# A change to a kernel

A Trainium2 kernel in raw Bass. Each change is traced through the code before it is run; then its result is given, and at the end why.

## The inputs

From the reference program:

~~~python
D_MODEL = 1024
BATCH = 1
SEQ = 128
DEPTH = 1
DEC_BATCH = 1
DEC_SEQ = 512
PAST_LEN = 128
F32 = jnp.float32
GRID_W = 64
D_MIX = 512
A_HEADS = 8
A_HD = 64
A_LORA_W = 64
A_LORA_A = 64
A_LORA_G = 128
B_HEADS = 8
B_HD = 64
WIN_R = 8
WIN_C = 16
C_GROUP = 16
C_GROUPS = D_MIX // C_GROUP
C_STATE = 64
N_EXPERTS = 64
TOP_K = 8
N_GROUPS = 8
TOPK_GROUPS = 4
D_EXPERT = 128
D_SHARED = 128
ROUTED_SCALE = 2.5
LN_EPS = 1e-5
GN_EPS = 64e-5
NEG = -1e30
Q_BLOCK = 128
DN_ALPHA = (2 * DEPTH) ** 0.25
DN_BETA = (8 * DEPTH) ** -0.25
A_COLS = 3 * D_MIX + 2 * A_LORA_W + 2 * A_LORA_A + A_LORA_G
IN_COLS = A_COLS + 3 * D_MIX + D_MIX + 3 * D_MODEL
kernel_name = 'hybrid_rwkv7_natten_s5_moe_diffusion_step'
~~~

## The kernel

This version passes the check below. Parts that the changes do not touch are left out, as marked.

~~~python
# ... lines 1 to 3 stand in the diff
from concourse import mybir
from concourse.alu_op_type import AluOpType as ALU
F32 = mybir.dt.float32
F32R = mybir.dt.float32r
I32 = mybir.dt.int32
U32 = mybir.dt.uint32
ACT = mybir.ActivationFunctionType
AX = mybir.AxisListType
ds = bass.ds
P = 128
D = 1024
KT = D // P
TS, TP = 512, 128
N = TS + TP
NT = N // P
MIX = 512
MT = MIX // P
HEADS, HD = 8, 64
ACOLS = 3 * MIX + 2 * 64 + 2 * 64 + 128
RT = ACOLS // P
QCOL, KCOL, VCOL, UCOL, GCOL = ACOLS, ACOLS + MIX, ACOLS + 2 * MIX, ACOLS + 3 * MIX, ACOLS + 4 * MIX
GRID_W, WIN_C, WIN_R = 64, 16, 8
GRID_H = TS // GRID_W
NDR, NDC = 2 * WIN_R - 1, 2 * WIN_C - 1
# ... lines 28 to 30 left out
E_N, E_F, TOPK = 64, 128, 8
EGROUPS, TOPG = 8, 4
# ... lines 33 to 41 left out
class Chain:
    def __init__(self, eng, sem, base=0):
        self.eng, self.sem, self.base, self.n = eng, sem, base, 0
    def __call__(self, ins):
        self.n += 1
        ins.then_inc(self.sem, 1)
        self.eng.wait_ge(self.sem, self.base + self.n)
class Mem:
    pass
def sems(nc, m, names):
    new = [nc.alloc_semaphore(name) for name in names.split()]
    m.phase_sems += new
    return new
def clear_sems(nc, m):
    nc.clear_and_free_semaphores(m.phase_sems)
    m.phase_sems = []
    nc.all_engine_barrier()
# ... lines 59 to 63 left out
G_N, G_CH, G_ST = 32, 16, 64
GP = G_N // 2
CH = 8
# ... lines 67 to 92 left out
def s5_cmul(eng, link, out_re, out_im, xr, xi, yr, yi, t, negate_im=False):
# ... lines 94 to 106 left out
def front_phase(nc, m, a):
    with ExitStack() as ctx:
        def sb(name, shape, dt=F32):
            return ctx.enter_context(nc.sbuf_tensor(name, shape, dt))
        def pb(name, shape):
            return ctx.enter_context(nc.psum_tensor(name, shape, F32))
# ... lines 113 to 123 left out
        ps_s, ps_p = pb("ps_s", [P, 2, 512]), pb("ps_p", [P, 2, 512])
# ... lines 125 to 128 left out
        def s5b(name, shape):
            return s5c.enter_context(nc.sbuf_tensor(name, shape, F32))
# ... lines 131 to 144 left out
        early = yc[:].rearrange("p k n -> p (k n)")
# ... lines 146 to 162 left out
        part = sb("ad_part", [P, 2, 2, 2 * P])
# ... lines 164 to 211 left out
        with nc.Block() as block:
# ... lines 213 to 311 left out
            def _(pool):
# ... lines 313 to 357 left out
                first, second = table(0), table(1)
# ... lines 359 to 377 left out
            def _(pe):
# ... lines 379 to 418 left out
                def local(i, d, j4):
# ... lines 420 to 422 left out
                    for j in range(4):
                        jj = 4 * j4 + j
                        for c in range(2):
                            for e in range(2):
                                pr = slice(e * G_ST, (e + 1) * G_ST)
# ... lines 428 to 440 left out
                def lora_mm(n):
                    kind, f, d = lora(n)
                    wt, tile = (w2, LW_T) if kind == 0 else (a2, LA_T)
                    pr = slice(d * HD, (d + 1) * HD)
# ... lines 445 to 662 left out
            def _(dve):
# ... lines 664 to 749 left out
                first, second = table(0), table(1)
# ... lines 751 to 875 left out
def s5_scan(nc, m, a):
    NSL = 2 * NC
    with ExitStack() as ctx:
        def sb(name, shape):
            return ctx.enter_context(nc.sbuf_tensor(name, shape, F32))
# ... lines 881 to 884 left out
        vt = sb("s5_vta", [P, 2, 2, GP, CH, G_CH])
# ... lines 886 to 890 left out
        def pb(name, shape):
            return ctx.enter_context(nc.psum_tensor(name, shape, F32))
# ... lines 893 to 896 left out
        ps_g = pb("ps_5g", [P, 2, 512])
# ... lines 898 to 902 left out
        gs = sb("s5_gs", [P, 2, N])
# ... lines 904 to 909 left out
            def _(sp):
                for c in range(2):
                    for d in range(2):
                        sp.dma_start(atT[:, c, d].rearrange("p j q -> p (j q)"), m.at_dram[c, d]).then_inc(at_land[2 * c + d], 16)
                for t in range(GATE_RING):
                    gate_weights(nc, m, a, sp, t)
                sp.dma_start(tt_sb[:].rearrange("p g q -> p (g q)"), m.tt_dram).then_inc(m.s_lt, 16)
                for c in range(2):
                    for d in range(2):
                        sp.dma_start(vt[:, c, d].rearrange("p j t h -> p (j t h)"), m.vt_dram[c, d]).then_inc(m.s_lt, 16)
                for t in range(GT_S5):
                    sp.wait_ge(m.g5_mm, t + 1)
                    gate_weights(nc, m, a, sp, t + GATE_RING)
                    sp.wait_ge(m.g5_sg, t + 1)
                    sp.dma_start(m.g_dram[t], gs[:, t % 2]).then_inc(g5_out[t % 2], 16)
                for b in range(2):
                    sp.wait_ge(g5_out[b], 16 * (GT_S5 // 2))
# ... lines 927 to 1020 left out
        with nc.Block() as block:
            @block.sync
            def _(sp):
                sp.dma_start(glu_w, a["s5_w_glu"].rearrange("(k p) n -> p k n", p=P)).then_inc(m.s_glu_w, 16)
                for f in range(MT):
                    sp.wait_ge(m.s_yc5, f + 1)
                    sp.dma_start(m.y_dram[2, :, f], yc[:, f]).then_inc(m.s_sp5, 16)
            @block.gpsimd
            def _(pool):
                pool.wait_ge(m.s_fin_sb, 1)
                pool.dma_start(a["new_s5_re"].rearrange("d (j e) p -> (d j) (e p)", e=2), finT[0:32, :]).then_inc(m.s_out5, 16)
                pool.dma_start(a["new_s5_im"].rearrange("d (j e) p -> (d j) (e p)", e=2), finT[32:64, :]).then_inc(m.s_out5, 16)
                pool.wait_ge(m.s_out5, 32)
            @block.tensor
            def _(pe):
                nc.tensor.transpose(ps_g[0:G_ST, 0, 0:P], fin[:].rearrange("p c d j -> p (c d j)"), m.ident[:]).then_inc(m.s_fin_mm, 1)
                pe.wait_ge(m.s_lt, 80)
                def outputs(j4):
# ... lines 1039 to 1045 left out
                    for j in range(4):
                        for d in range(2):
                            for c in range(2):
                                for e in range(2):
                                    pr = slice(e * G_ST, (e + 1) * G_ST)
# ... lines 1051 to 1055 left out
                def turned(f):
                    pe.wait_ge(m.s_y5_sb, f + 1)
                    pe.wait_ge(m.s_wt_sb, f + 1)
                    if f:
                        pe.wait_ge(m.s_f5_sb, 2 * f)
                    for t in range(CH):
                        last = nc.tensor.transpose(ps_u[:, t // 4, t % 4, 0:NC], ut[0:NC, f, t * P:(t + 1) * P],
                                                   m.ident[0:NC, 0:NC])
                    last.then_inc(m.s_f5_mm, 1)
# ... lines 1065 to 1084 left out
            def _(dve):
                V = nc.vector
                dve.wait_ge(m.s_fin_mm, 1)
                V.tensor_copy(finT, ps_g[0:G_ST, 0, 0:P]).then_inc(m.s_fin_sb, 1)
# ... lines 1089 to 1109 left out
            def _(act):
                def evict(j4):
                    act.wait_ge(m.s_y5_mm, 2 * j4 + 2)
                    nc.scalar.activation(by_token(j4, 1), y_out(j4, 1), ACT.Identity).then_inc(m.s_wt_sb, 1)
# ... lines 1114 to 1129 left out
GT = 3 * D // P
RF_PAD = 7552
GT_S5 = 8
GATE_RING = 3
def gate_weights(nc, m, a, eng, t):
    eng.dma_start(m.g_w[:, t % GATE_RING], a["w_in_t"][:, :, GCOL + t * P:GCOL + (t + 1) * P]).then_inc(m.g_land[t % GATE_RING], 16)
FILL_START = "GGGGAGGGGA"
FILL_GRAM, FILL_LAST, FILL_TURNED, FILL_MID, FILL_LEVEL = "GA", "G", "AG", "GA", "A"
FILL_RHS, FILL_SOLVE, FILL_STATE, FILL_NEXT = "G", "G", "GA", "GA"
def rwkv_phase(nc, m, a):
    with ExitStack() as ctx:
        def sb(name, shape):
            return ctx.enter_context(nc.sbuf_tensor(name, shape, F32))
        m.vt = m.yc[:].rearrange("p k n -> p (k n)").rearrange("p (t c) -> p t c", t=NT)
        m.yo = sb("yo", [P, NT, MIX])
        m.lg = sb("lg", [P, N])
# ... lines 1146 to 1152 stand in the diff
    def __call__(self, pattern):
        for x in pattern:
            next(self.turn[x], None)
    def rest(self):
        self("AG" * (2 * NT))
def gate_lane(nc, m, a, ctx):
    hT, w, land, WR = m.hT, m.g_w, m.g_land, GATE_RING
    gs = ctx.enter_context(nc.sbuf_tensor("gt_s", [P, 2, N], F32))
    ps_s = ctx.enter_context(nc.psum_tensor("ps_gs", [P, 512], F32))
    ps_p = ctx.enter_context(nc.psum_tensor("ps_gp", [P, 512], F32))
    m.b_mm, m.b_sg, m.b_o0, m.b_o1 = sems(nc, m, "b_mm b_sg b_o0 b_o1")
# ... lines 1164 to 1168 left out
    def store(eng, t):
        eng.wait_ge(m.b_sg, t - GT_S5 + 1)
        eng.dma_start(m.g_dram[t], gs[:, t % 2]).then_inc(out[t % 2], 16)
# ... lines 1172 to 1183 left out
    def pe_lane(pe):
        for t in range(GT_S5, GT):
            pe.wait_ge(land[t % WR], 16 * (t // WR + 1))
# ... lines 1187 to 1195 left out
    def act_lane(act):
        for t in range(GT_S5, GT):
# ... lines 1198 to 1203 left out
            nc.scalar.activation(gs[:, t % 2, TS:N], ps_p[:, 0:TP], ACT.Sigmoid).then_inc(m.b_sg, 1)
# ... lines 1205 to 1209 left out
        last = mm(out[b], l[:, b], r, start=start, stop=stop)
    return last
def attention_lane(nc, m, a, ctx):
# ... lines 1213 to 1215 left out
    def sb(name, shape):
        return ctx.enter_context(nc.sbuf_tensor(name, shape, F32))
# ... lines 1218 to 1229 left out
    rpb_dram = nc.dram_tensor("rpb_dram", [HEADS * NDR, 127], F32)
    (m.n_ck, m.n_cv, m.n_rpb, m.n_rp0, m.n_rp, m.n_rpw, m.n_rev, m.n_lo, m.n_msk, m.n_tlo, m.n_thi, m.n_in0, m.n_in1,
     m.n_ck_mm, m.n_ckT, m.n_sc, m.n_lk, m.n_st, m.n_ex, m.n_tr, m.n_pA, m.n_pD, m.n_pv, m.n_o, m.n_rc, m.n_yt, m.n_yz,
     m.n_w0, m.n_w1) = sems(
        nc, m, "n_ck n_cv n_rpb n_rp0 n_rp n_rpw n_rev n_lo n_msk n_tlo n_thi n_in0 n_in1 n_ck_mm n_ckT n_sc n_lk n_st n_ex "
        "n_tr n_pA n_pD n_pv n_o n_rc n_yt n_yz n_w0 n_w1")
    land, wrote = [m.n_in0, m.n_in1], [m.n_w0, m.n_w1]
# ... lines 1237 to 1240 left out
    def pair_in(eng, q):
# ... lines 1242 to 1244 left out
        eng.dma_start(zq[:, b], m.z_dram[q]).then_inc(land[b], 16)
        eng.dma_start(zk[:, b], m.z_dram[MT + q]).then_inc(land[b], 16)
        eng.dma_start(zv[:, b], m.zv_dram[:, :, q * P:(q + 1) * P].rearrange("t p c -> p t c")).then_inc(land[b], 16)
    def sp_lane(sp):
# ... lines 1249 to 1252 left out
        for h in heads():
            for o in range(HSLOTS):
# ... lines 1255 to 1257 left out
                if h + 1 < HEADS:
                    if o == 4:
# ... lines 1260 to 1262 left out
                        src = bass.AP(rpb_dram, (h + 1) * NDR * 127, [[1, GRID_W], [127, NDR], [1, GRID_W]])
# ... lines 1264 to 1358 left out
        V = nc.vector
# ... lines 1360 to 1401 left out
    def act_lane(act):
        A = nc.scalar.activation
# ... lines 1404 to 1410 left out
        for h in range(HEADS):
            for i in range(NT):
# ... lines 1413 to 1423 left out
                if i < QT:
# ... lines 1425 to 1427 left out
                    A(pT[:, 0:TS], ps_x[:], ACT.Identity).then_inc(m.n_pA, 1)
# ... lines 1429 to 1431 left out
def rwkv_units(nc, m, a):
    STEPS = TS // P
    UNITS = 2 * (STEPS + 1)
    LJ = LEVELS - 1
    with ExitStack() as ctx:
        def sb(name, shape):
            return ctx.enter_context(nc.sbuf_tensor(name, shape, F32))
# ... lines 1439 to 1458 left out
        (m.c_vt, m.c_sg, m.c_ab, m.c_in, m.c_one, m.c_cs, m.c_d, m.c_ex, m.c_stage, m.c_gr, m.c_L, m.c_gd, m.c_y1, m.c_xd, m.c_x1, m.c_lj, m.c_g,
         m.c_gsb, m.c_yg, m.c_xg, m.c_yup, m.c_xup, m.c_kb_mm, m.c_kb, m.c_bo_mm, m.c_bo, m.c_stz, m.c_sts, m.c_rh_mm,
         m.c_rh, m.c_u_mm, m.c_un, m.c_y_mm, m.c_y, m.c_s_mm, m.c_s, m.c_st, m.c_sum, m.c_mu, m.c_yc, m.c_sq, m.c_sqs,
         m.c_var, m.c_pow, m.c_nrm, m.c_gn) = sems(
# ... lines 1463 to 1478 left out
        with nc.Block() as block:
            @block.sync
            def _(sp):
# ... lines 1482 to 1492 left out
                sp.wait_ge(m.s_sp5, 16 * MT)
                sp.dma_start(m.vt[:], m.vtok_dram.rearrange("t p c -> p t c")).then_inc(m.c_vt, 16)
                sp.dma_start(m.lg[:], m.lg_dram).then_inc(m.c_vt, 16)
                for n in range(UNITS):
                    fill(FILL_GRAM + FILL_LAST + FILL_TURNED + 5 * FILL_MID + 4 * FILL_LEVEL)
                    if n + 2 < UNITS:
                        load(n + 2)
                    if n == 1:
                        sp.dma_start(m.g2w[:], a["rwkv_g2"]).then_inc(m.f_w, 16)
                        sp.dma_start(m.gng[:], a["rwkv_gn_g"].partition_broadcast(P)).then_inc(m.f_gn, 16)
# ... lines 1503 to 1508 stand in the diff
                fill = Lane(t_pe(pe), g_pe(pe))
                fill(FILL_START)
                for n in range(UNITS):
                    d = n % 2
                    pe.wait_ge(m.c_ab, n + 1)
                    r_, a_, k_, b_ = rh[:, d], ah[:, d], kh[:], bh[:]
                    rows, cols = coupling(d)
                    if n:
                        pe.wait_ge(m.c_un, n)
                        pe.wait_ge(m.c_s, n)
# ... lines 1519 to 1562 left out
                    for j in range(LJ):
# ... lines 1564 to 1595 left out
                        for g in range(2):
# ... lines 1597 to 1606 left out
                            for q in range(MT):
                                if j == LJ - 1:
                                    yg = mm(bank[g][cols, q, 0:HD], xi[rows, g, q, :], gg[rows, g, q, :], start=True, stop=True)
                                else:
                                    for own, other in ((half[0], half[1]), (half[1], half[0])):
                                        yg = mm(bank[g][own, q, 0:HD], xi[other, g, q, :], gg[other, g, q, :], start=True, stop=True)
                                    for b in half:
                                        xg = mm(bank[2 + g][b, q, 0:HD], gg[b, g, q, :], xi[b, g, q, :], start=True, stop=True)
# ... lines 1615 to 1757 left out
            def _(act):
# ... lines 1759 to 1780 left out
                for n in range(UNITS):
# ... lines 1782 to 1791 left out
                    for b, out in ((2, ktok), (3, btok)):
                        act.wait_ge(m.c_kb_mm, n * 2 + b - 1)
                        A(out[:], bank[b][:].rearrange("p q c -> p (q c)"), ACT.Identity).then_inc(m.c_kb, 1)
                    fill(FILL_TURNED[1])
                    for j in range(LJ):
                        for g in range(2):
# ... lines 1798 to 1800 left out
                            A(gg[b, g], bank[g][b, :, 0:HD], ACT.Identity).then_inc(m.c_gsb, 1)
                        if j == LJ - 1:
                            for e in range(2):
                                act.wait_ge(m.c_rh_mm, n * 2 + 2)
                                A(rhs[:, e], bank[2 + e][:, :, 0:HD], ACT.Identity).then_inc(m.c_rh, 1)
# ... lines 1806 to 1814 left out
                    A(un[:], u_ps, ACT.Identity, scale=-1.0).then_inc(m.c_un, 1)
# ... lines 1816 to 1818 left out
                    for e in range(2):
                        act.wait_ge(m.c_y_mm, n * 2 + e + 1)
                        A(ys[:, e:HEADS:2, :], bank[2 + e][:, :, 0:HD], ACT.Identity).then_inc(m.c_y, 1)
# ... lines 1822 to 1825 left out
            def _(pool):
                G = nc.gpsimd
                fill = Lane(t_pool(pool), iter(()))
                def hats(n):
# ... lines 1830 to 1834 left out
                    if n >= 2:
                        pool.wait_ge(m.c_s_mm, n - 1)
# ... lines 1837 to 1841 left out
                def centre(n):
                    pool.wait_ge(m.c_mu, n + 1)
                    G.tensor_tensor(ys[:], ys[:], mv[:, 1].unsqueeze(2).to_broadcast([P, HEADS, HD]), ALU.subtract).then_inc(m.c_yc, 1)
                def scaled(n):
# ... lines 1846 to 1848 left out
                    G.tensor_tensor(ys[:], ys[:], mv[:, 3].unsqueeze(2).to_broadcast([P, HEADS, HD]), ALU.mult).then_inc(m.c_nrm, 1)
# ... lines 1850 to 1852 left out
                    yo = m.yo[:, chunk(n), :]
                    G.tensor_tensor(yo, yo, ys[:].rearrange("p h v -> p (h v)"), ALU.add).then_inc(m.c_gn, 1)
                hats(0)
                fill(FILL_START)
                for n in range(UNITS):
# ... lines 1858 to 1874 left out
                        if j == 1 and n:
                            scaled(n - 1)
                        if j < LJ - 1:
                            fill(FILL_MID)
                        if j < LJ - 1:
                            fill(FILL_LEVEL)
                    if n + 1 < UNITS:
                        hats(n + 1)
                    fill(FILL_RHS + FILL_SOLVE + FILL_STATE + FILL_NEXT)
# ... lines 1884 to 1983 stand in the diff
            @block.sync
            def _(sp):
                for t, (n, f) in enumerate(ORDER):
# ... lines 1987 to 2014 stand in the diff
                    if t and t % FT == 0:
                        pe.wait_ge(m.g_ylo, MT + t // FT)
                    if t >= 2:
                        pe.wait_ge(m.g_pr, t - 1)
                    for o, sl in ((pb_0[:, b, 0:NH], slice(0, NH)), (pb_1[:, b, 0:NH], slice(NH, N))):
                        for k in range(MT):
                            if t == 0:
                                pe.wait_ge(m.g_ylo, k + 1)
# ... lines 2023 to 2028 stand in the diff
                def rounded(t):
                    act.wait_ge(land[t % 4], 16 * (t // 4 + 1))
                    if t >= 2:
# ... lines 2032 to 2067 stand in the diff
                        dve.wait_ge(m.g_sum, t - FT - 1)
                    o = mT[:, f] if t < FT else pr[:, b]
                    V.tensor_tensor(o[:, 0:NH], gs[:, t % 4, 0:NH], pb_0[:, b, 0:NH], ALU.mult)
                    V.tensor_tensor(o[:, NH:N], gs[:, t % 4, NH:N], pb_1[:, b, 0:NH], ALU.mult).then_inc(m.g_pr, 1)
                    if t >= FT:
                        dve.wait_ge(m.g_pr, t + 1)
                        V.tensor_tensor(mT[:, f], mT[:, f], pr[:, b], ALU.add).then_inc(m.g_sum, 1)
                    if t % FT == FT - 2 and t // FT < 2:
                        branch(t // FT + 1)
def norm_stats(V, dve, link, m, x, st, mv, sqv, sq, t):
    V.bn_stats(st[:, 0], x[:, 0:512])
    link(V.bn_stats(st[:, 1], x[:, 512:1024]))
    link(V.bn_aggr(mv[:, 0:2], st.rearrange("p s c -> p (s c)")))
# ... lines 2081 to 2084 left out
JOBS = (N * TOPK + E_N * (SLOTS - 1)) // SLOTS + 1
JG = 4
GROUPS = (JOBS + JG - 1) // JG
JCOLS = JG * GROUPS + JG
def residual_router_phase(nc, m, a):
    FT = D // P
    GE = E_N // EGROUPS
    mT = m.mT
    SELECT = ((0, 2), (2, 4), (4, 5))
    with ExitStack() as ctx:
        def sb(name, shape, dt=F32):
            return ctx.enter_context(nc.sbuf_tensor(name, shape, dt))
        wo, g1, s2, b2 = m.wo, m.g1, m.s2, m.b2
        lng, lnb = sb("mg_lng", [P, D]), sb("mg_lnb", [P, D])
        h2, tp = m.xg[:, 0:2], m.xg[:, 2:4]
        st, mv = sb("mg_st", [P, NT, 2, 6]), sb("mg_mv", [P, NT, 4])
# ... lines 2101 to 2103 left out
        top, gates, slot = m.top, m.gates, m.slot
# ... lines 2105 to 2108 left out
        before, ones = sb("ro_before", [P, P]), sb("ro_ones", [P, P])
# ... lines 2110 to 2119 left out
        ps_t = ctx.enter_context(nc.psum_tensor("ps_mtr", [P, 2, 512], F32))
# ... lines 2121 to 2125 left out
        (m.o_h2, m.o_hw0, m.o_hw1, m.o_mm, m.o_dve, m.o_sq, m.o_nrm, m.o_ln, m.o_t_mm, m.o_ht, m.o_tp, m.o_pl, m.o_sqv, m.o_lv,
         m.t_w, m.t_b, m.t_mm, m.t_sc, m.t_iota, m.t_const, m.t_dve, m.t_ch, m.t_cnt, m.t_hot, m.t_tid, m.t_je, m.t_row,
         m.u_w, m.u_wd, m.u_up, m.u_sg, m.u_hu, m.u_hh, m.u_dn, m.u_acc) = sems(
# ... lines 2129 to 2131 left out
        with nc.Block() as block:
            @block.sync
            def _(sp):
                sp.dma_start(lng[:], a["ln1_g"].partition_broadcast(P)).then_inc(m.o_lv, 16)
                sp.dma_start(lnb[:], a["ln1_b"].partition_broadcast(P)).then_inc(m.o_lv, 16)
                sp.dma_start(rw[:], a["router_w"].rearrange("(k p) e -> p k e", p=P)).then_inc(m.t_w, 16)
                sp.dma_start(rb[:], a["router_bias"].partition_broadcast(P)).then_inc(m.t_b, 16)
                sp.dma_start(wg[:], a["sh_w_gate"].rearrange("(k p) f -> p k f", p=P)).then_inc(m.u_w, 16)
                sp.dma_start(wu[:], a["sh_w_up"].rearrange("(k p) f -> p k f", p=P)).then_inc(m.u_w, 16)
                sp.dma_start(wd[:], a["sh_w_down"]).then_inc(m.u_wd, 16)
                for t in range(NT):
                    sp.wait_ge(m.o_h2, t + 1)
                    sp.dma_start(m.h2_dram[t * P:(t + 1) * P, :], h2[:, t % 2]).then_inc(m.o_hw[t % 2], 16)
                sp.wait_ge(m.o_hw[0], 16 * ((NT + 1) // 2))
                sp.wait_ge(m.o_hw[1], 16 * (NT // 2))
            @block.gpsimd
            def _(pool):
# ... lines 2149 to 2155 left out
                G.iota(tok_i[:, NT * TOPK:], pattern=[[0, 1]], base=0, channel_multiplier=1).then_inc(m.t_iota, 1)
# ... lines 2157 to 2269 left out
            def _(act):
# ... lines 2271 to 2274 left out
                def turned(t):
                    for h in range(2):
                        act.wait_ge(m.o_t_mm, 2 * t + h + 1)
                        A(m.h2T[:, 4 * h:4 * h + 4, t * P:(t + 1) * P], ps_t[:, h].rearrange("p (k c) -> p k c", k=4),
                          ACT.Identity).then_inc(m.o_ht, 1)
# ... lines 2280 to 2300 left out
            def _(dve):
# ... lines 2302 to 2322 left out
                def select(i):
# ... lines 2324 to 2335 left out
                    for t in range(t0, t1):
                        gj = grp[:, t].unsqueeze(1).to_broadcast([P, EGROUPS, EGROUPS])
# ... lines 2338 to 2411 left out
def moe_phase(nc, m, a):
    with ExitStack() as ctx:
        def sb(name, shape, dt=F32):
            return ctx.enter_context(nc.sbuf_tensor(name, shape, dt))
# ... lines 2416 to 2418 left out
        xg = m.xg
# ... lines 2420 to 2425 left out
        ps_g, ps_u = (ctx.enter_context(nc.psum_tensor(x, [P, 512], F32)) for x in ("ps_jg", "ps_ju"))
# ... lines 2427 to 2441 left out
        with nc.Block() as block:
            @block.sync
            def _(sp):
                def group(i):
                    for s in range(JG):
                        n = i * JG + s
                        e = sp.value_load(m.jobs[0:1, ds(n, 1)], min_val=0, max_val=E_N - 1)
                        wait(sp, m.j_up, n - (JG - 1))
                        sp.dma_start(wg[:, s], gate_w[ds(e, 1)].rearrange("e p k f -> p (e k) f")).then_inc(w_land[s], 16)
                        sp.dma_start(wu[:, s], up_w[ds(e, 1)].rearrange("e p k f -> p (e k) f")).then_inc(w_land[s], 16)
                        wait(sp, m.j_dn, n - (JG - 1))
                        sp.dma_start(wd[:, s], a["exp_w_down"][ds(e, 1)].rearrange("e f d -> f (e d)")).then_inc(d_land[s], 16)
                run(sp, group)
# ... lines 2455 to 2526 left out
            def _(act):
                def turned(s, n):
                    act.wait_ge(m.j_turn, n + 1)
                    wait(act, m.j_up, n - 1)
                    nc.scalar.activation(xT[:, s], ps_x[:, s].rearrange("p (k c) -> p k c", k=KT), ACT.Identity).then_inc(m.j_xt, 1)
# ... lines 2532 to 2577 left out
def combine_phase(nc, m, a):
    with ExitStack() as ctx:
        def sb(name, shape, dt=F32):
            return ctx.enter_context(nc.sbuf_tensor(name, shape, dt))
# ... lines 2582 to 2587 left out
        g2, lng, lnb = m.g2, m.ln2g, m.ln2b
        st = sb("cb_st", [P, NT, 2, 6])
# ... lines 2590 to 2599 left out
        with nc.Block() as block:
            @block.sync
            def _(sp):
                y_tok = m.yj_dram.rearrange("(t p j) d -> t p j d", p=P, j=TOPK)
                for q in range(2 * NT):
                    if q >= NR:
                        t, h = (q - NR) // 2, q % 2
                        sp.wait_ge(m.e_mm, 2 * t + h + 1)
                        if h:
                            sp.wait_ge(m.e_used, (t + 1) * (TOPK - BYPE))
                    j0 = (q % 2) * HALF
                    if q == 0:
                        sp.dma_start(rows[0][:, 0:HALF // 2], y_tok[0, :, 0:HALF // 2, :]).then_inc(m.e_first, 16)
                        sp.dma_start(rows[0][:, HALF // 2:], y_tok[0, :, HALF // 2:HALF, :]).then_inc(m.e_land[0], 16)
                    else:
                        sp.dma_start(rows[q % NR], y_tok[q // 2, :, j0:j0 + HALF, :]).then_inc(m.e_land[q % NR], 16)
                sp.wait_ge(m.e_aff, 2)
                sp.dma_start(a["y_prompt"][:, left], m.acc[:, NT - 1, left]).then_inc(m.e_outl, 16)
                sp.wait_ge(m.e_outl, 16)
            @block.gpsimd
            def _(pool):
                def weights(t):
                    nc.gpsimd.tensor_tensor(weight(t), m.ident[:].unsqueeze(1).to_broadcast([P, BYPE, P]),
                                            m.gj[:, t, 0:BYPE].unsqueeze(2).to_broadcast([P, BYPE, P]), ALU.mult).then_inc(m.e_dg, 1)
# ... lines 2624 to 2637 left out
            def _(pe):
                for t in range(NT):
                    pe.wait_ge(m.e_dg, t + 1)
                    if t >= 2:
                        pe.wait_ge(m.e_sum, t - 1)
                    for j in range(BYPE):
                        b = piece(t, j)
                        if b == 0 and j == 0:
                            pe.wait_ge(m.e_first, 16)
                        elif j % HALF == (HALF // 2 if b == 0 else 0):
                            pe.wait_ge(m.e_land[b % NR], 16 * (b // NR + 1))
                        for h in range(2):
                            last = nc.tensor.matmul(ps[:, t % 2, ts512(h)], weight(t)[:, j, :], rows[b % NR][:, j % HALF, ts512(h)],
                                                    start=(j == 0), stop=(j == BYPE - 1))
                        if j == HALF - 1 or j == BYPE - 1:
                            last.then_inc(m.e_mm, 1)
            @block.scalar
            def _(act):
                for t in range(NT):
                    act.wait_ge(m.e_sqv, t + 1)
                    nc.scalar.activation(mv[:, t, 3:4], mv[:, t, 2:3], ACT.Sqrt).then_inc(m.e_sq, 1)
            @block.vector
            def _(dve):
                V = nc.vector
                link = Chain(dve, m.e_dve)
                for t in range(NT):
                    x, c = m.acc[:, t], t // (NT - 1)
                    for j in range(BYPE, TOPK):
# ... lines 2666 to 2669 left out
                        V.scalar_tensor_tensor(x, rows[b % NR][:, j % HALF], m.gj[:, t, j:j + 1], x, ALU.mult, ALU.add).then_inc(m.e_used, 1)
                    dve.wait_ge(m.e_used, (t + 1) * (TOPK - BYPE))
# ... lines 2672 to 2677 left out
                    V.tensor_scalar(x, x, mv[:, t, 0:1], mv[:, t, 3:4], ALU.subtract, ALU.mult).then_inc(m.e_nrm, 1)
# ... lines 2679 to 2684 left out
def build(nc, a):
# ... lines 2686 to 2689 left out
    m.yj_dram = nc.dram_tensor("yj_dram", [N * TOPK, D], F32).ap()
    m.u_dram = nc.dram_tensor("u_dram", [8, P, MT, N], F32).ap()
    m.g_dram = nc.dram_tensor("g_dram", [GT, P, N], F32).ap()
# ... lines 2693 to 2695 left out
    m.tt_dram = nc.dram_tensor("tt_dram", [P, G_N * P], F32).ap()
    m.vtok_dram = nc.dram_tensor("vtok_dram", [NT, P, MIX], F32).ap()
    m.lg_dram = nc.dram_tensor("lg_dram", [P, N], F32).ap()
    m.zv_dram = nc.dram_tensor("zv_dram", [NT, P, MIX], F32).ap()
    m.y_dram = nc.dram_tensor("y_dram", [3, P, MT, N], F32).ap()
    with ExitStack() as ctx:
        m.phase_sems = []
        def sb(stack, name, shape):
            return stack.enter_context(nc.sbuf_tensor(name, shape, F32))
        m.ident = sb(ctx, "ident", [P, P])
# ... lines 2706 to 2711 stand in the diff
            m.lev = sb(mixer, "lev", [P, 2, LEVELS, P])
            m.smask, m.imask = sb(mixer, "smask", [P, 2, P]), sb(mixer, "imask", [P, 2, P])
            m.st, m.rkh = sb(mixer, "st", [P, 2, MT, HD]), sb(mixer, "rkh", [P, MT, 2])
            m.bon, m.neghalf = sb(mixer, "bon", [P, NT, HEADS]), sb(mixer, "neghalf", [P, HEADS])
            m.hT = sb(mixer, "hT", [P, KT, N])
            m.yc = sb(mixer, "yc", [P, MT, N])
            front_phase(nc, m, a)
            clear_sems(nc, m)
            m.g_w = sb(mixer, "gt_w", [P, GATE_RING, KT, P])
            m.g_land = [nc.alloc_semaphore(f"g_land{r}") for r in range(GATE_RING)]
# ... lines 2722 to 2744 stand in the diff
            clear_sems(nc, m)
            m.g2 = sb(tail, "cb_g2", [P, 2, D])
            m.ln2g, m.ln2b = sb(tail, "cb_lng", [P, D]), sb(tail, "cb_lnb", [P, D])
            moe_phase(nc, m, a)
            clear_sems(nc, m)
            combine_phase(nc, m, a)
_INS = {
    "x_prompt": (TP, D), "x_sample": (TS, D), "c": (1, D), "cache_na_k": (HEADS, 128, HD),
    "cache_na_v": (HEADS, 128, HD), "state_rwkv": (2, HEADS, HD, HD), "state_s5_re": (2, 32, 64),
    "state_s5_im": (2, 32, 64), "c_ctx": (D,), "w_ada": (D, 6 * D), "b_ada": (6 * D,), "w_in": (D, GCOL + 3 * D),
    "rwkv_mu": (ACOLS,), "rwkv_w0": (2, MIX), "rwkv_w2": (128, MIX), "rwkv_a0": (2, MIX), "rwkv_a2": (128, MIX),
    "rwkv_g2": (128, MIX), "rwkv_kk": (MIX,), "rwkv_ka": (MIX,), "rwkv_rk": (MIX,), "rwkv_gn_g": (MIX,),
    "rwkv_gn_b": (MIX,), "na_rpb": (HEADS * NDR, NDC), "s5_a_re": (2, 32, 64), "s5_a_im": (2, 32, 64),
    "s5_log_dt": (2, 32), "s5_b_re": (32, 64, 16), "s5_b_im": (32, 64, 16), "s5_c_re": (32, 16, 64),
    "s5_c_im": (32, 16, 64), "s5_d": (MIX,), "s5_w_glu": (MIX, MIX), "s5_b_glu": (MIX,), "w_branch": (3, MIX, D),
    "w_out": (D, D), "ln1_g": (D,), "ln1_b": (D,), "router_w": (D, E_N), "router_bias": (E_N,),
    "exp_w_gate": (E_N, D, E_F), "exp_w_up": (E_N, D, E_F), "exp_w_down": (E_N, E_F, D), "sh_w_gate": (D, E_F),
    "sh_w_up": (D, E_F), "sh_w_down": (E_F, D), "ln2_g": (D,), "ln2_b": (D,),
}
_OUTS = {"y_prompt": (TP, D), "y_sample": (TS, D), "new_k": (HEADS, TP, HD), "new_v": (HEADS, TP, HD),
         "new_rwkv": (2, HEADS, HD, HD), "new_s5_re": (2, 32, 64), "new_s5_im": (2, 32, 64)}
_RETURNED = {"y_prompt": (1, TP, D), "y_sample": (1, TS, D), "new_k": (1, 1, HEADS, TP, HD),
             "new_v": (1, 1, HEADS, TP, HD), "new_rwkv": (1, 1, 2, HEADS, HD, HD), "new_s5_re": (1, 1, 2, 32, 64),
# ... lines 2768 to 2774 left out
    for name, shape in _INS.items():
        arrays["in_" + name] = np.ascontiguousarray(inputs[name]).reshape(shape)
        a[name] = nc.dram_tensor("in_" + name, shape, F32, kind="ExternalInput").ap()
    for name, shape in _OUTS.items():
# ... lines 2779 to 2782 left out
~~~

## The check

Each version is built for the chip and then run in the instruction-level simulator with its race detector on. The run must end, and the outputs must be finite and agree with the reference within bounds. A version can fail by a data race, a semaphore race, a deadlock, NaN or inf, wrong values, a read of memory that it has not written, or a refusal by the build. The simulator fills memory that was never written with NaN and refuses most reads of bytes that still belong to an earlier tile.

## Change 1, to the kernel above

~~~diff
--- before.py
+++ after.py
@@ -1,3 +1,4 @@
+import math
 import itertools
 from contextlib import ExitStack
 import concourse.bass as bass
@@ -1146,7 +1147,6 @@
         m.g2w, m.gng, m.gnb = (sb(x, [P, MIX]) for x in ("rf_g2", "rf_gng", "rf_gnb"))
         m.f_w, m.f_gn = sems(nc, m, "f_w f_gn")
         rwkv_units(nc, m, a)
-        rwkv_finish(nc, m, a)
 class Lane:
     def __init__(self, attn, gate):
         self.turn = {"A": attn, "G": gate}
@@ -1503,6 +1503,8 @@
                         sp.dma_start(m.gnb[:], a["rwkv_gn_b"].partition_broadcast(P)).then_inc(m.f_gn, 16)
                     fill(FILL_LEVEL + FILL_RHS + FILL_SOLVE + FILL_STATE + FILL_NEXT)
                 fill.rest()
+                sp.wait_ge(m.c_s_mm, UNITS)
+                m.merge_first(sp)
             @block.tensor
             def _(pe):
                 mm = nc.tensor.matmul
@@ -1884,100 +1886,71 @@
                 centre(UNITS - 1)
                 scaled(UNITS - 1)
                 fill.rest()
-def rwkv_finish(nc, m, a):
-    with ExitStack() as ctx:
-        def sb(name, shape):
-            return ctx.enter_context(nc.sbuf_tensor(name, shape, F32))
-        g2, gg_, gb = m.g2w, m.gng, m.gnb
-        bv = sb("rf_bv", [P, NT, HEADS, HD])
-        so = sb("rf_so", [HD, 2, HEADS, HD])
-        sb("rf_under", [P, RF_PAD])
-        ya = sb("rf_ya", [P, MT, N])
-        ps_g = ctx.enter_context(nc.psum_tensor("ps_fg", [P, 2, 512], F32))
-        ps_t = ctx.enter_context(nc.psum_tensor("ps_ft", [P, 2, 512], F32))
-        ps_s = ctx.enter_context(nc.psum_tensor("ps_fs", [P, 2, 512], F32))
-        (m.f_g_mm, m.f_bv, m.f_y, m.f_t_mm, m.f_t, m.f_s_mm, m.f_s, m.f_out, m.f_dve) = sems(
-            nc, m, "f_g_mm f_bv f_y f_t_mm f_t f_s_mm f_s f_out f_dve")
-        with nc.Block() as block:
-            @block.sync
-            def _(sp):
-                sp.wait_ge(m.f_s, 2)
-                sp.dma_start(a["new_rwkv"].rearrange("d h v k -> v d h k"), so[:]).then_inc(m.f_out, 16)
-                sp.wait_ge(m.f_t, NT)
-                sp.dma_start(m.y_dram[0], ya[:]).then_inc(m.f_ya, 16)
-                sp.wait_ge(m.f_out, 16)
-            @block.tensor
-            def _(pe):
-                for d in range(2):
-                    for q in range(MT):
-                        last = nc.tensor.transpose(ps_s[0:HD, d, q * P:(q + 1) * P], m.st[:, d, q, :], m.ident[:])
-                    last.then_inc(m.f_s_mm, 1)
-                pe.wait_ge(m.f_w, 16)
-                for t in range(NT):
-                    if t >= 2:
-                        pe.wait_ge(m.f_y, t - 1)
-                    nc.tensor.matmul(ps_g[:, t % 2, :], m.lg[:, t * P:(t + 1) * P], g2[:], start=True, stop=True).then_inc(m.f_g_mm, 1)
-                for t in range(NT):
-                    pe.wait_ge(m.f_y, t + 1)
-                    if t >= 2:
-                        pe.wait_ge(m.f_t, t - 1)
-                    for q in range(MT):
-                        last = nc.tensor.transpose(ps_t[:, t % 2, q * P:(q + 1) * P], m.yo[:, t, q * P:(q + 1) * P], m.ident[:])
-                    last.then_inc(m.f_t_mm, 1)
-            @block.gpsimd
-            def _(pool):
-                for t in range(NT):
-                    nc.gpsimd.tensor_tensor(bv[:, t], m.vt[:, t].rearrange("p (h v) -> p h v", h=HEADS),
-                                            m.bon[:, t].unsqueeze(2).to_broadcast([P, HEADS, HD]), ALU.mult).then_inc(m.f_bv, 1)
-            @block.vector
-            def _(dve):
-                V = nc.vector
-                link = Chain(dve, m.f_dve)
-                dve.wait_ge(m.f_gn, 32)
-                for t in range(NT):
-                    y = m.yo[:, t]
-                    link(V.tensor_tensor(y, y, gg_[:], ALU.mult))
-                    link(V.scalar_tensor_tensor(y, gb[:], 2.0, y, ALU.mult, ALU.add))
-                    dve.wait_ge(m.f_bv, t + 1)
-                    link(V.tensor_tensor(y, y, bv[:, t].rearrange("p h v -> p (h v)"), ALU.add))
-                    dve.wait_ge(m.f_g_mm, t + 1)
-                    V.tensor_tensor(y, y, ps_g[:, t % 2, :], ALU.mult).then_inc(m.f_y, 1)
-            @block.scalar
-            def _(act):
-                for d in range(2):
-                    act.wait_ge(m.f_s_mm, d + 1)
-                    nc.scalar.activation(so[:, d].rearrange("v h k -> v (h k)"), ps_s[0:HD, d, :], ACT.Identity).then_inc(m.f_s, 1)
-                for t in range(NT):
-                    act.wait_ge(m.f_t_mm, t + 1)
-                    nc.scalar.activation(ya[:, :, t * P:(t + 1) * P], ps_t[:, t % 2, :].rearrange("p (q c) -> p q c", q=MT),
-                                         ACT.Identity).then_inc(m.f_t, 1)
 def mm3(nc, out, w_hi, w_lo, x_hi, x_lo, first, last):
     nc.tensor.matmul(out, w_hi, x_hi, start=first, stop=False)
     nc.tensor.matmul(out, w_hi, x_lo, start=False, stop=False)
     return nc.tensor.matmul(out, w_lo, x_hi, start=False, stop=last)
+MERGE_ORDER = [(n, f) for n in (1, 2, 0) for f in range(D // P)]
+def merge_buffers(nc, m, a, early):
+    tail, out = [], []
+    def sb(room, name, shape, dt=F32):
+        room.append(4 * math.prod(shape[1:]) + 31 & ~31)
+        return early.enter_context(nc.sbuf_tensor(name, shape, dt))
+    m.gj = sb(tail, "gj", [P, NT, TOPK])
+    m.slot, m.gates = sb(tail, "ro_slot", [P, NT, E_N]), sb(tail, "ro_gates", [P, NT, E_N])
+    m.top = sb(tail, "ro_top", [P, NT, 8])
+    m.row, m.tid = (sb(tail, x, [P, JCOLS], I32) for x in ("row", "tid"))
+    m.jobs, m.last_group = (sb(tail, x, [1, w], I32) for x, w in (("jobs", P), ("last_group", 1)))
+    m.x1 = sb(tail, "x1", [P, NT, D])
+    m.mT = sb(tail, "mT", [P, D // P, N])
+    m.acc = sb(tail, "acc", [P, NT, D])
+    m.xg = sb(tail, "me_xg", [P, JG, D])
+    m.h2T = sb(tail, "h2T", [P, KT, N])
+    m.wo = sb(out, "mg_wo", [P, D // P, D])
+    m.mods = sb(out, "mg_mods", [P, 3, 2, D])
+    m.g1, m.s2, m.b2 = (m.mods[:, i] for i in range(3))
+    def part(x, spec, start, size):
+        return x[:].rearrange(spec)[:, start:start + size]
+    y_in = part(m.mods, "p a c d -> p (a c d)", 0, 2 * MT * N).rearrange("p (b k n) -> p b k n", b=2, k=MT)
+    m.y_in = [y_in[:, 0], y_in[:, 1]]
+    m.m_w = part(m.h2T, "p k n -> p (k n)", 0, 4 * MIX).rearrange("p (r k c) -> p r k c", r=4, k=MT)
+    m.m_gs = part(m.h2T, "p k n -> p (k n)", 4 * MIX, 4 * N).rearrange("p (r n) -> p r n", r=4)
+    m.m_pr = part(m.xg, "p s d -> p (s d)", 0, 2 * N).rearrange("p (b n) -> p b n", b=2)
+    m.f_so = part(m.xg, "p s d -> p (s d)", F_SO, 2 * MIX).rearrange("p (d h k) -> p d h k", d=2, h=HEADS)
+    m.f_bv = part(m.acc, "p t d -> p (t d)", 0, NT * MIX).rearrange("p (t h v) -> p t h v", t=NT, h=HEADS)
+    m.f_ya = part(m.x1, "p t d -> p (t d)", F_YA, MT * N).rearrange("p (k n) -> p k n", k=MT)
+    return sum(tail), sum(out)
+F_SO, F_YA = 2184, 2056
+def merge_first(nc, m, a, sp):
+    w, gs, y_in = m.m_w, m.m_gs, m.y_in[0]
+    w_br = a["w_branch"].rearrange("n (k p) d -> n p k d", p=P)
+    for t, (n, f) in enumerate(MERGE_ORDER[:4]):
+        sp.dma_start(w[:, t], w_br[n, :, :, f * P:(f + 1) * P]).then_inc(m.g_land_w[t], 16)
+        if t == 0:
+            for k in range(MT):
+                sp.dma_start(y_in[:, k], m.y_dram[n, :, k]).then_inc(m.g_quarter[k], 16)
+        sp.dma_start(gs[:, t], m.g_dram[n * (D // P) + f]).then_inc(m.g_land_s[t], 16)
 def merge_phase(nc, m, a):
     FT = D // P
     NH = N // 2
-    ORDER = [(n, f) for n in (1, 2, 0) for f in range(FT)]
+    ORDER = MERGE_ORDER
     LAST = len(ORDER)
-    mT = m.mT
+    mT, w, gs, pr, y_in = m.mT, m.m_w, m.m_gs, m.m_pr, m.y_in
+    bv, so, ya = m.f_bv, m.f_so, m.f_ya
+    g2, gg_, gb = m.g2w, m.gng, m.gnb
     with ExitStack() as c2:
         def sb2(name, shape, dt=F32):
             return c2.enter_context(nc.sbuf_tensor(name, shape, dt))
         y_hi, y_lo = sb2("mg_yh", [P, 2, MT, N], F32R), sb2("mg_yl", [P, 2, MT, N], F32R)
         w_hi, w_lo = sb2("mg_wh", [P, 2, MT, P], F32R), sb2("mg_wl", [P, 2, MT, P], F32R)
-        pr = m.xg[:].rearrange("p s d -> p (s d)")[:, 0:2 * N].rearrange("p (b n) -> p b n", b=2)
-        y_in = m.acc[:].rearrange("p t d -> p (t d)")[:, 0:2 * MT * N].rearrange("p (b k n) -> p b k n", b=2, k=MT)
-        h2_flat = m.h2T[:].rearrange("p k n -> p (k n)")
-        w = h2_flat[:, 0:4 * MIX].rearrange("p (r k c) -> p r k c", r=4, k=MT)
-        gs = h2_flat[:, 4 * MIX:4 * MIX + 4 * N].rearrange("p (r n) -> p r n", r=4)
         pb_0, pb_1 = (c2.enter_context(nc.psum_tensor(x, [P, 2, 512], F32)) for x in ("ps_b0", "ps_b1"))
-        (m.g_q0, m.g_q1, m.g_q2, m.g_q3, m.g_y1, m.g_y2, m.g_w0, m.g_w1, m.g_w2, m.g_w3, m.g_s0, m.g_s1, m.g_s2, m.g_s3, m.g_yhi, m.g_ylo, m.g_whi,
-         m.g_wlo, m.g_b_mm, m.g_pr, m.g_sum, m.o_w, m.o_x, m.o_g) = sems(
-            nc, m, "g_q0 g_q1 g_q2 g_q3 g_y1 g_y2 g_w0 g_w1 g_w2 g_w3 g_s0 g_s1 g_s2 g_s3 g_yhi g_ylo g_whi g_wlo g_b_mm g_pr g_sum "
-            "o_w o_x o_g")
-        y_quarter, y_land = [m.g_q0, m.g_q1, m.g_q2, m.g_q3], {1: m.g_y1, 2: m.g_y2}
-        land, g_land = [m.g_w0, m.g_w1, m.g_w2, m.g_w3], [m.g_s0, m.g_s1, m.g_s2, m.g_s3]
+        ps_g = c2.enter_context(nc.psum_tensor("ps_fg", [P, 2, 512], F32))
+        ps_t = c2.enter_context(nc.psum_tensor("ps_ft", [P, 2, 512], F32))
+        (m.g_y2, m.g_yhi, m.g_ylo, m.g_whi, m.g_wlo, m.g_b_mm, m.g_pr, m.g_sum, m.o_w, m.o_x, m.o_g) = sems(
+            nc, m, "g_y2 g_yhi g_ylo g_whi g_wlo g_b_mm g_pr g_sum o_w o_x o_g")
+        (m.f_g_mm, m.f_bvd, m.f_y, m.f_t_mm, m.f_t, m.f_s_mm, m.f_s, m.f_out, m.f_dve) = sems(
+            nc, m, "f_g_mm f_bvd f_y f_t_mm f_t f_s_mm f_s f_out f_dve")
+        y_quarter, land, g_land = m.g_quarter, m.g_land_w, m.g_land_s
         w_br = a["w_branch"].rearrange("n (k p) d -> n p k d", p=P)
         w_out = a["w_out"].rearrange("(k p) d -> p k d", p=P)
         with nc.Block() as block:
@@ -1987,28 +1960,50 @@
                     if t >= 4:
                         sp.wait_ge(m.g_wlo, t - 3)
                         sp.wait_ge(m.g_pr, t - 3)
-                    if t == 4:
-                        sp.dma_start(y_in[:, 1], m.y_dram[ORDER[FT][0]]).then_inc(m.g_y1, 16)
-                    if t == 12:
-                        sp.wait_ge(m.f_ya, 16)
-                        sp.dma_start(y_in[:, 0], m.y_dram[ORDER[2 * FT][0]]).then_inc(m.g_y2, 16)
-                    sp.dma_start(w[:, t % 4], w_br[n, :, :, f * P:(f + 1) * P]).then_inc(land[t % 4], 16)
-                    if t == 0:
-                        for k in range(MT):
-                            sp.dma_start(y_in[:, 0, k], m.y_dram[n, :, k]).then_inc(y_quarter[k], 16)
-                    sp.dma_start(gs[:, t % 4], m.g_dram[n * FT + f]).then_inc(g_land[t % 4], 16)
+                    if t == 3:
+                        sp.dma_start(y_in[1], m.y_dram[ORDER[FT][0]]).then_inc(m.g_y2, 16)
+                        sp.wait_ge(m.f_s, 2)
+                        sp.dma_start(a["new_rwkv"].rearrange("d h v k -> v d h k"), so[0:HD]).then_inc(m.f_out, 16)
+                    if t >= 4:
+                        sp.dma_start(w[:, t % 4], w_br[n, :, :, f * P:(f + 1) * P]).then_inc(land[t % 4], 16)
+                        sp.dma_start(gs[:, t % 4], m.g_dram[n * FT + f]).then_inc(g_land[t % 4], 16)
                     if t % 3 == 2:
                         sp.dma_start(m.wo[:, t // 3], w_out[:, t // 3]).then_inc(m.o_w, 16)
+                sp.wait_ge(m.f_out, 16)
             @block.gpsimd
             def _(pool):
                 G = nc.gpsimd
+                BONUS = {0: (0, 1), 1: (2, 3), 2: (4,)}
                 for t in range(LAST):
                     pool.wait_ge(m.g_whi, t + 1)
                     if t >= 2:
                         pool.wait_ge(m.g_b_mm, t - 1)
                     G.tensor_tensor(w_lo[:, t % 2], w[:, t % 4], w_hi[:, t % 2].bitcast(F32), ALU.subtract).then_inc(m.g_wlo, 1)
+                    for i in BONUS.get(t, ()):
+                        G.tensor_tensor(bv[:, i], m.vt[:, i].rearrange("p (h v) -> p h v", h=HEADS),
+                                        m.bon[:, i].unsqueeze(2).to_broadcast([P, HEADS, HD]), ALU.mult).then_inc(m.f_bvd, 1)
             @block.tensor
             def _(pe):
+                def gated(i):
+                    if i >= 2:
+                        pe.wait_ge(m.f_y, i - 1)
+                    nc.tensor.matmul(ps_g[:, i % 2, :], m.lg[:, i * P:(i + 1) * P], g2[:], start=True, stop=True).then_inc(m.f_g_mm, 1)
+                def turned(i):
+                    pe.wait_ge(m.f_y, i + 1)
+                    if i >= 2:
+                        pe.wait_ge(m.f_t, i - 1)
+                    else:
+                        pe.wait_ge(m.f_s, i + 1)
+                    for q in range(MT):
+                        last = nc.tensor.transpose(ps_t[:, i % 2, q * P:(q + 1) * P], m.yo[:, i, q * P:(q + 1) * P], m.ident[:])
+                    last.then_inc(m.f_t_mm, 1)
+                for d in range(2):
+                    for q in range(MT):
+                        last = nc.tensor.transpose(ps_t[0:HD, d, q * P:(q + 1) * P], m.st[:, d, q, :], m.ident[:])
+                    last.then_inc(m.f_s_mm, 1)
+                pe.wait_ge(m.f_w, 16)
+                gated(0)
+                gated(1)
                 for t in range(LAST):
                     b, y = t % 2, t // FT % 2
                     pe.wait_ge(m.g_wlo, t + 1)
@@ -2023,6 +2018,10 @@
                             last = mm3(nc, o, w_hi[:, b, k, :], w_lo[:, b, k, :], y_hi[:, y, k, sl], y_lo[:, y, k, sl],
                                        k == 0, k == MT - 1)
                     last.then_inc(m.g_b_mm, 1)
+                    if 1 <= t <= NT:
+                        turned(t - 1)
+                        if t + 1 < NT:
+                            gated(t + 1)
             @block.scalar
             def _(act):
                 A = nc.scalar.activation
@@ -2032,36 +2031,69 @@
                         act.wait_ge(m.g_b_mm, t - 1)
                     A(w_hi[:, t % 2], w[:, t % 4], ACT.Identity).then_inc(m.g_whi, 1)
                 def branch(b):
-                    act.wait_ge(y_land[b], 16)
-                    if b == 2:
+                    if b == 1:
+                        act.wait_ge(m.g_y2, 16)
+                        src = y_in[1]
+                    else:
+                        act.wait_ge(m.f_t, NT)
                         act.wait_ge(m.g_b_mm, FT)
-                    A(y_hi[:, b % 2], y_in[:, b % 2], ACT.Identity).then_inc(m.g_yhi, 1)
+                        src = ya
+                    A(y_hi[:, b % 2], src, ACT.Identity).then_inc(m.g_yhi, 1)
                 rounded(0)
                 for k in range(MT):
                     act.wait_ge(y_quarter[k], 16)
-                    A(y_hi[:, 0, k], y_in[:, 0, k], ACT.Identity).then_inc(m.g_yhi, 1)
+                    A(y_hi[:, 0, k], y_in[0][:, k], ACT.Identity).then_inc(m.g_yhi, 1)
+                for d in range(2):
+                    act.wait_ge(m.f_s_mm, d + 1)
+                    A(so[0:HD, d].rearrange("v h k -> v (h k)"), ps_t[0:HD, d, :], ACT.Identity).then_inc(m.f_s, 1)
                 ROWS = [(row, which, c) for row, which in ((m.g1, GATE1), (m.s2, SCALE2), (m.b2, SHIFT2)) for c in range(2)]
                 for t in range(LAST):
                     if t + 1 < LAST:
                         rounded(t + 1)
-                    if 1 <= t <= len(ROWS):
-                        row, which, c = ROWS[t - 1]
+                    if 1 <= t <= NT:
+                        act.wait_ge(m.f_t_mm, t)
+                        A(ya[:, :, (t - 1) * P:t * P], ps_t[:, (t - 1) % 2, :].rearrange("p (q c) -> p q c", q=MT),
+                          ACT.Identity).then_inc(m.f_t, 1)
+                    if FT <= t < FT + len(ROWS):
+                        row, which, c = ROWS[t - FT]
+                        if t == FT:
+                            act.wait_ge(m.g_ylo, MT + 1)
                         act.dma_start(row[:, c], m.mods_dram[c, which * D:(which + 1) * D].partition_broadcast(P)).then_inc(m.o_g, 16)
                     if t % FT == FT - 3 and t // FT < 2:
                         branch(t // FT + 1)
+                act.wait_ge(m.g_ylo, MT + 2)
+                act.wait_ge(m.f_bvd, NT)
                 act.dma_start(m.x1[:, 0:NT - 1], a["x_sample"].rearrange("(t p) d -> p t d", p=P)).then_inc(m.o_x, 16)
                 act.dma_start(m.x1[:, NT - 1], a["x_prompt"]).then_inc(m.o_x, 16)
             @block.vector
             def _(dve):
                 V = nc.vector
+                link = Chain(dve, m.f_dve)
                 def branch(b):
                     dve.wait_ge(m.g_yhi, MT + b)
-                    V.tensor_tensor(y_lo[:, b % 2], y_in[:, b % 2], y_hi[:, b % 2].bitcast(F32), ALU.subtract).then_inc(m.g_ylo, 1)
+                    V.tensor_tensor(y_lo[:, b % 2], y_in[1] if b == 1 else ya, y_hi[:, b % 2].bitcast(F32),
+                                    ALU.subtract).then_inc(m.g_ylo, 1)
+                def finish(i):
+                    y = m.yo[:, i]
+                    if i == 0:
+                        dve.wait_ge(m.f_gn, 32)
+                    link(V.tensor_tensor(y, y, gg_[:], ALU.mult))
+                    link(V.scalar_tensor_tensor(y, gb[:], 2.0, y, ALU.mult, ALU.add))
+                    dve.wait_ge(m.f_bvd, i + 1)
+                    link(V.tensor_tensor(y, y, bv[:, i].rearrange("p h v -> p (h v)"), ALU.add))
+                    dve.wait_ge(m.f_g_mm, i + 1)
+                    V.tensor_tensor(y, y, ps_g[:, i % 2, :], ALU.mult).then_inc(m.f_y, 1)
                 for k in range(MT):
                     dve.wait_ge(m.g_yhi, k + 1)
-                    V.tensor_tensor(y_lo[:, 0, k], y_in[:, 0, k], y_hi[:, 0, k].bitcast(F32), ALU.subtract).then_inc(m.g_ylo, 1)
+                    V.tensor_tensor(y_lo[:, 0, k], y_in[0][:, k], y_hi[:, 0, k].bitcast(F32), ALU.subtract).then_inc(m.g_ylo, 1)
                 for t, (n, f) in enumerate(ORDER):
                     b = t % 2
+                    if t < NT:
+                        finish(t)
+                    if t == 3:
+                        dve.wait_ge(m.f_bvd, NT)
+                    if t == FT:
+                        dve.wait_ge(m.f_t_mm, NT)
                     dve.wait_ge(m.g_b_mm, t + 1)
                     dve.wait_ge(g_land[t % 4], 16 * (t // 4 + 1))
                     if t >= 2 and t >= FT + 2:
@@ -2706,6 +2738,8 @@
         m.pcol = sb(ctx, "pcol", [P, NPCOL])
         m.modT = sb(ctx, "modT", [P, 2, KT, 2])
         m.c_silu = sb(ctx, "c_silu", [P, KT, 2])
+        with ExitStack() as early:
+            tail_bytes, out_bytes = merge_buffers(nc, m, a, early)
         with ExitStack() as mixer:
             m.pc = sb(mixer, "s5_pc", [P, 4, 2, GP])
             m.a8 = sb(mixer, "s5_a8", [P, 2, 2, 2, GP])
@@ -2722,23 +2756,15 @@
             m.s_sp5 = nc.alloc_semaphore("s_sp5")
             s5_scan(nc, m, a)
             clear_sems(nc, m)
-            m.f_ya = nc.alloc_semaphore("f_ya")
+            lands = [nc.alloc_semaphore(f"g_{x}{r}") for x in "qws" for r in range(4)]
+            m.phase_sems += lands
+            m.g_quarter, m.g_land_w, m.g_land_s = lands[0:4], lands[4:8], lands[8:12]
+            m.merge_first = lambda sp: merge_first(nc, m, a, sp)
             rwkv_phase(nc, m, a)
         with ExitStack() as tail:
-            m.x1 = sb(tail, "x1", [P, NT, D])
-            m.mT = sb(tail, "mT", [P, D // P, N])
-            m.h2T = sb(tail, "h2T", [P, KT, N])
-            m.acc = sb(tail, "acc", [P, NT, D])
-            m.gj = sb(tail, "gj", [P, NT, TOPK])
-            m.slot, m.gates = sb(tail, "ro_slot", [P, NT, E_N]), sb(tail, "ro_gates", [P, NT, E_N])
-            m.top = sb(tail, "ro_top", [P, NT, 8])
-            m.row, m.tid = (tail.enter_context(nc.sbuf_tensor(x, [P, JCOLS], I32)) for x in ("row", "tid"))
-            m.jobs, m.last_group = (tail.enter_context(nc.sbuf_tensor(x, [1, w], I32)) for x, w in (("jobs", P), ("last_group", 1)))
-            m.xg = sb(tail, "me_xg", [P, JG, D])
             with ExitStack() as out:
-                m.wo = sb(out, "mg_wo", [P, D // P, D])
-                m.g1, m.s2, m.b2 = (sb(out, x, [P, 2, D]) for x in ("mg_g1", "mg_s2", "mg_b2"))
-                clear_sems(nc, m)
+                sb(tail, "tail_room", [P, tail_bytes // 4])
+                sb(out, "out_room", [P, out_bytes // 4])
                 merge_phase(nc, m, a)
                 nc.all_engine_barrier()
                 residual_router_phase(nc, m, a)
~~~

### Trace

**Step 1, the diff in order.**
- `import math`, used by the size sums.
- `rwkv_phase` drops `rwkv_finish`; `yo`, `lg`, `g2w`, `gng`, `gnb` are now read after that function's stack has closed.
- The units' SP stream adds `wait_ge(m.c_s_mm, UNITS)` and `merge_first`: 4 `w` tiles, 4 `gs` tiles and 4 quarters of `y_in[0]`.
- `merge_buffers` allocates the tail tensors on `early`, which closes at once; views `m_w`, `m_gs`, `m_pr`, `f_so`, `f_bv`, `f_ya` lie inside them.
- `merge_phase` absorbs bonus, gate matmul, group-norm finish, transposes and state output; `ps_fg` and `ps_ft` join `pb_0` and `pb_1`.
- `build` reserves `tail_room` and `out_room`, moves the tail tensors out, drops `f_ya` and one `clear_sems`, and adds 12 landing semaphores.

**Step 2, addresses.** The bytes count from the end of `c_silu`. `SLOTS` and `LEVELS` are defined in left-out lines; the fill counts (5 `FILL_MID`, hence `LJ` = 6) give `LEVELS` = 7, and `SLOTS` = 128 is taken, giving `JCOLS` = 108. The early layout is: small tensors 0–4320, x1 –24800, mT –45280, acc –65760, xg –82144, h2T –102624, wo –135392, mods –159968.

The mixer layout is: pc, a8, lev –8192, masks –10240, st –12288, rkh, bon, neghalf –12512, hT –32992, yc (`vt`) –43232, g_w –55520, yo –65760, lg –68320, g2w –70368, gng –72416, gnb –74464, then the units' own buffers.

**Step 3, do the views cover live data?**
- `f_bv`: 45280–55520, inside g_w, ending where yo starts.
- `f_ya`: 4320 + 8224 = 12544–22784, inside hT, past bon.
- `f_so`: 65760 + 8736 = 74496–78592, past gnb.
- `m_pr`: 65760–70880, over lg, g2w and part of gng, all live until the finish ends.
- `mT[:, f]`: 24800 + 2560f; f = 3 spans 32480–35040 and enters `vt`.
- x1: 4320–24800, over st, bon and `f_ya`.

The offsets fit the live set closely, so the waits must now be checked.

**Step 4, `mT` over `vt`.** Tiles f = 0..2 end at 32480, inside the dead hT. At t = 3 DVE executes `dve.wait_ge(m.f_bvd, NT)` before writing, and Pool's five bonus products are the only remaining readers of `vt`. Tile 7 ends at 45280, where `f_bv` begins.

**Step 5, `pr` over lg and g2w.** `pr` is first written at t = 8. `if t == FT: dve.wait_ge(m.f_t_mm, NT)` precedes it; the fifth transpose group follows `gated(4)` on PE and waits `f_y` 5, so the last reads of lg, g2w and gng have completed.

**Step 6, x1, g1 and y_in.** ACT's x1 DMA waits `g_ylo` 6, when DVE has read `ya`, and `f_bvd` 5, when bon is read. The reads of st precede `f_s_mm`, on which ACT itself waited. The `mods` rows are loaded from t = 8 after `g_ylo` ≥ 5, so both `y_in` halves have been consumed by ACT and DVE. SP loads `y_in[1]` at t = 3 and ACT waits `g_y2` 16 before `branch(1)` reads it.

**Step 7, PSUM.** Four tensors of 2 banks make 8 banks. The state transposes use `ps_t` banks 0 and 1; `turned(0)` waits `f_s` 1 and `turned(1)` waits `f_s` 2, later ones `f_t` i−1. `gated(i)` for i ≥ 2 waits `f_y` i−1, after DVE has read that bank. No bank is shared by two engines at once.

**Step 8, deadlock?** PE start: state transposes, `f_w` (loaded in the units block), `gated(0)`, `gated(1)`. ACT: `rounded(0)`, quarters, then `f_s`. DVE: four `y_lo`, then `finish(0)`, needing `f_bvd` 1 (Pool t = 0) and `f_g_mm` 1, both available. PE t = 1 then runs `turned(0)` on `f_y` 1 and issues `gated(2)`; DVE `finish(2)` needs `f_g_mm` 3, which follows PE t = 1 only.

Middle: `finish(4)` needs `gated(4)` after PE t = 3, which needs `g_pr` 2 and `turned(2)` with `f_t` 1. ACT gives that at its t = 1. ACT t = 3 runs `rounded(4)` on `g_b_mm` 3 and SP's tile 4, which needs `g_wlo` 1 and `g_pr` 1. SP's `f_s` wait at t = 3 depends on none of the later tiles.

Later: ACT at t = 8 waits `g_ylo` 5 from DVE t = 6. Its `rounded(9)` waited `g_b_mm` 8, and PE t = 7 needs only `g_wlo` 8 and `g_pr` 6. ACT's `branch(2)` at t = 13 finds `f_t` 5; DVE's is at t = 14, before PE t = 16 needs `g_ylo` 6. No cycle appears.

**Step 9, prefetch inside the units block.** The writes go to 82144–100576 and 135392–145632. Is everything there dead once `c_s_mm` reaches UNITS? Pool's line for n ≥ 2 waits `c_s_mm` n−1, so the count is one per unit and 10 marks the last state matmul. ACT and Pool still work on `ys`, but its address is in left-out lines. `fill.rest()` runs the SP lanes to their end first; the final waits on `n_w0/1` and `b_o0/1`, which must cover `y_dram[1]` and `g_dram[8..11]`, are also left out. The printed lines show no conflict; this is the least certain point.

**Step 10, block order and semaphores.** Does dropping `clear_sems` lose the order of `yo` before the finish? The removed `rwkv_finish` read `m.yo` and overwrote units memory in a second `Block` with no wait on `c_gn`, and passed, so the block's end supplies that order. The 12 landing semaphores start fresh, rise in steps of 16 with a slot per semaphore as the Trainium skill asks (one semaphore per in-flight slot), and are cleared later through `phase_sems`. About 152 named ones are live through the router, below the 256 the skill gives.

**Step 11, space and legality.** `4 * prod + 31 & ~31` parses as (4p + 31) & ~31. Tail, out and the c2 tensors total 159968 + 49152 = 209120, the same tensors as before, so the peak does not grow; `NPCOL` is hidden. Pool touches only SBUF (`bv`, `vt`, `bon`). The DVE multiply has one PSUM input. `so[0:HD]` keeps the 64-partition shape.

**Step 12, weighing.** No printed line yields a fault. The riskiest new access is the early write of `w`, `gs` and `y_in[0]`, guarded by `sp.wait_ge(m.c_s_mm, UNITS)` after `fill.rest()`; a data race there is the main alternative. The forecast is a pass.

Verdict before the run: it passes the check (chance of passing: 73 in 100).

### Result

The version passed the check. It also gave the right result on a Trainium2 chip.

## Why change 1 passed

A near version read memory that it had not written, or went out of bounds:

~~~text
RuntimeError: Attempt to read data for sbuf tensor h2T (id: 155) accessed memory that's potentially conflicting with
  - e_h2T (line 1895, 
~~~

From that version to this one:

~~~diff
--- before.py
+++ after.py
@@ -1,2 +1,3 @@
+import math
 import itertools
 from contextlib import ExitStack
@@ -1891,7 +1892,9 @@
     return nc.tensor.matmul(out, w_lo, x_hi, start=False, stop=last)
 MERGE_ORDER = [(n, f) for n in (1, 2, 0) for f in range(D // P)]
-def merge_buffers(nc, m, a, tail, out, prefix=""):
-    def sb(stack, name, shape, dt=F32):
-        return stack.enter_context(nc.sbuf_tensor(prefix + name, shape, dt))
+def merge_buffers(nc, m, a, early):
+    tail, out = [], []
+    def sb(room, name, shape, dt=F32):
+        room.append(4 * math.prod(shape[1:]) + 31 & ~31)
+        return early.enter_context(nc.sbuf_tensor(name, shape, dt))
     m.gj = sb(tail, "gj", [P, NT, TOPK])
     m.slot, m.gates = sb(tail, "ro_slot", [P, NT, E_N]), sb(tail, "ro_gates", [P, NT, E_N])
@@ -1917,6 +1920,8 @@
     m.f_bv = part(m.acc, "p t d -> p (t d)", 0, NT * MIX).rearrange("p (t h v) -> p t h v", t=NT, h=HEADS)
     m.f_ya = part(m.x1, "p t d -> p (t d)", F_YA, MT * N).rearrange("p (k n) -> p k n", k=MT)
+    return sum(tail), sum(out)
 F_SO, F_YA = 2184, 2056
-def merge_first(nc, m, a, sp, w, gs, y_in):
+def merge_first(nc, m, a, sp):
+    w, gs, y_in = m.m_w, m.m_gs, m.y_in[0]
     w_br = a["w_branch"].rearrange("n (k p) d -> n p k d", p=P)
     for t, (n, f) in enumerate(MERGE_ORDER[:4]):
@@ -2735,6 +2740,5 @@
         m.c_silu = sb(ctx, "c_silu", [P, KT, 2])
         with ExitStack() as early:
-            merge_buffers(nc, m, a, early, early, "e_")
-            first = m.m_w, m.m_gs, m.y_in[0]
+            tail_bytes, out_bytes = merge_buffers(nc, m, a, early)
         with ExitStack() as mixer:
             m.pc = sb(mixer, "s5_pc", [P, 4, 2, GP])
@@ -2756,9 +2760,10 @@
             m.phase_sems += lands
             m.g_quarter, m.g_land_w, m.g_land_s = lands[0:4], lands[4:8], lands[8:12]
-            m.merge_first = lambda sp: merge_first(nc, m, a, sp, *first)
+            m.merge_first = lambda sp: merge_first(nc, m, a, sp)
             rwkv_phase(nc, m, a)
         with ExitStack() as tail:
             with ExitStack() as out:
-                merge_buffers(nc, m, a, tail, out)
+                sb(tail, "tail_room", [P, tail_bytes // 4])
+                sb(out, "out_room", [P, out_bytes // 4])
                 merge_phase(nc, m, a)
                 nc.all_engine_barrier()
~~~

The easiest place to break was the prefetch in the units block. `merge_first` writes `w`, `gs` and `y_in[0]` there, and `merge_phase` reads them only after the mixer stack has closed.

The near version called `merge_buffers` twice. The prefetch wrote through `first`, views of the `e_`-prefixed tensors. The second call, on `tail` and `out`, rebound `m.m_w` and `m.m_gs` to a new `h2T`. The message reports a read of `h2T` conflicting with `e_h2T`. The reader is likely the first use of `w` or `gs`; the message does not name the instruction.

Here `early.enter_context(nc.sbuf_tensor(name, shape, dt))` makes each tensor once. `w, gs, y_in = m.m_w, m.m_gs, m.y_in[0]` in the writer and `m.m_w, m.m_gs` in the reader are the same views. `sb(tail, "tail_room", [P, tail_bytes // 4])` and `out_room` hold the bytes without a second tensor being written or read over them, so the buffers that `merge_phase` allocates (`mg_yh`, `mg_yl`, `mg_wh`, `mg_wl`) land above.

The deciding rule comes from the message and the stated check: for most reads, SBUF bytes must be read under the tensor that wrote them. The timing half rests on `fill.rest()` and `sp.wait_ge(m.c_s_mm, UNITS)`; the race detector reported nothing there.

The trace in hindsight. The forecast was right. Steps 3 to 6 carried it: the views recount to the stated bytes, and each overlap with data that `merge_phase` still reads has a printed wait; the overlaps with `hT` and `g_w`, dead by then, rest on the end of the units block. The 152 semaphores and 209120 bytes also recount.

One risk was left unasked. Step 1 notes that `early` "closes at once", but no step tests whether the prefetched bytes are later read under the tensor that wrote them, which is the near version's fault. Step 12 ranked only the timing of that write.

Step 2 assumed `SLOTS` and inferred `LEVELS` from the printed fill counts, since their definitions are left out, and step 9 left the address of `ys` and the final lane waits open. The run shows no conflict there in the simulator, and the chip's result was right; neither shows the hidden lines themselves.

To carry over. When a prefetch is moved ahead of the phase that consumes it, check that writer and reader use the same tensor object and not a second allocation at the same address. Then check that the later stack reserves those bytes.
